# A change to a kernel

A Trainium2 kernel in Tile for eight cores. Each change is traced through the code before it is run; then its result is given, and at the end why.

## The inputs

From the reference program:

~~~python
D_MODEL = 1024
BATCH = 1
SEQ = 1024
DEPTH = 1
CHUNK = 64
N_META = 16
BLOCK = math.gcd(N_META, CHUNK)
N_MIXERS = 2
N_LAYERS_A = (DEPTH + N_MIXERS - 1) // N_MIXERS
N_LAYERS_B = DEPTH // N_MIXERS
EPS = 1e-6
D_FF = 2816
A_HEADS = 8
A_DK = D_MODEL // 2 // A_HEADS
A_DV = D_MODEL // A_HEADS
A_CONV = 4
A_QK = A_HEADS * A_DK
A_V = A_HEADS * A_DV
A_COLS = 2 * A_QK + 2 * A_V + 2 * A_HEADS
B_HEADS = 8
B_DK = 128
B_DV = D_MODEL // B_HEADS
B_F = B_HEADS * B_DK
B_I = B_HEADS * B_DV
B_COLS = 2 * B_F + 2 * B_I
kernel_name = 'hybrid_mlstm_hgrn2_macaron_trunk'
_drawn_inputs = setup_float32
def setup_float32(seed: int = 0) -> dict:
    key = jax.random.key(0)
    ks = jax.random.split(key, 16)
    f32 = jnp.float32
    x = jax.random.normal(ks[0], (BATCH, SEQ, D_MODEL), f32)
    meta_tokens = jax.random.normal(ks[1], (N_META, D_MODEL), f32)
    norm_gains = 1.0 + 0.1 * jax.random.normal(ks[2], (DEPTH, 6, D_MODEL), f32)
    ffn_w_in = jax.random.normal(ks[3], (DEPTH, 2, D_MODEL, 2 * D_FF), f32) * D_MODEL ** -0.5
    ffn_w_out = jax.random.normal(ks[4], (DEPTH, 2, D_FF, D_MODEL), f32) * D_FF ** -0.5
    a_w_in = jax.random.normal(ks[5], (N_LAYERS_A, D_MODEL, A_COLS), f32) * D_MODEL ** -0.5
    a_conv_w = jax.random.normal(ks[6], (N_LAYERS_A, A_CONV, 2 * A_QK), f32) * A_CONV ** -0.5
    a_conv_b = 0.01 * jax.random.normal(ks[7], (N_LAYERS_A, 2 * A_QK), f32)
    i_bias = 0.1 * jax.random.normal(ks[8], (N_LAYERS_A, A_HEADS), f32)
    f_bias_a = jnp.linspace(3.0, 6.0, A_HEADS, dtype=f32)[None, :] + 0.1 * jax.random.normal(ks[9], (N_LAYERS_A, A_HEADS), f32)
    a_gate_b = jnp.concatenate([i_bias, f_bias_a], axis=-1)
    a_w_out = jax.random.normal(ks[10], (N_LAYERS_A, A_V, D_MODEL), f32) * A_V ** -0.5
    b_w_in = jax.random.normal(ks[11], (N_LAYERS_B, D_MODEL, B_COLS), f32) * D_MODEL ** -0.5
    b_f_bias = 0.1 * jax.random.normal(ks[12], (N_LAYERS_B, B_F), f32)
    b_lb_raw = 0.5 * jax.random.normal(ks[13], (DEPTH, B_F), f32)
    b_g_norm = 1.0 + 0.1 * jax.random.normal(ks[14], (N_LAYERS_B, B_I), f32)
    b_w_out = jax.random.normal(ks[15], (N_LAYERS_B, B_I, D_MODEL), f32) * B_I ** -0.5
    return {'x': x, 'meta_tokens': meta_tokens, 'norm_gains': norm_gains, 'ffn_w_in': ffn_w_in,
            'ffn_w_out': ffn_w_out, 'a_w_in': a_w_in, 'a_conv_w': a_conv_w, 'a_conv_b': a_conv_b,
            'a_gate_b': a_gate_b, 'a_w_out': a_w_out, 'b_w_in': b_w_in, 'b_f_bias': b_f_bias,
            'b_lb_raw': b_lb_raw, 'b_g_norm': b_g_norm, 'b_w_out': b_w_out}
def setup_float32(seed=0):
    import zlib
    import numpy as np
    out = dict(_drawn_inputs(seed))
    spreads = {}
    factors = {'a_conv_b': 3.946}
    for name, (base, spread) in spreads.items():
        noise = np.random.default_rng([zlib.crc32(name.encode()), seed]).standard_normal(out[name].shape)
        drawn = base * np.exp(spread * noise) if base else spread * noise
        out[name] = __import__('jax').numpy.asarray(drawn.astype(out[name].dtype))
    for name, factor in factors.items():
        out[name] = (out[name] * factor).astype(out[name].dtype)
    return out
def setup_inputs():
    return {k: jnp.asarray(v).astype(jnp.bfloat16) for k, v in setup_float32(0).items()}
~~~

## The kernel

This version passes the check below. Parts that the changes do not touch are left out, as marked.

~~~python
import contextlib
import math
from concourse import mybir
import concourse.bass as bass
from concourse.libnrt import ArmIdentity
from concourse.replica_groups import get_dma_mask_from_physical
BF = mybir.dt.bfloat16
F32 = mybir.dt.float32
AF = mybir.ActivationFunctionType
ALU = mybir.AluOpType
ET = mybir.EngineType
GROUPS = [list(range(8))]
D = 1024
EPS = 1e-6
KSCALE = 8.0
NEG = -1.0e30
def core_at(arm, logical):
    return next(a.pa for a in (ArmIdentity(k, n=512) for k in range(512))
                if a.logical == logical and a.node_id_4 == arm.node_id_4)
def target(arm):
    return core_at(arm, arm.logical - arm.logical % 8)
def input_shard_spec():
    return {}
def bc(ap, axis, n):
    v = ap.unsqueeze(axis)
    shape = list(v.shape)
    shape[axis] = n
    return v.to_broadcast(shape)
def kernel(tc, ins, outs):
# ... lines 30 to 33 left out
    MT = [128, 128, 96]
    stack = contextlib.ExitStack()
    with stack:
# ... lines 37 to 41 left out
        def bank(name):
            return pp.tile([128, 512], F32, name=name, tag="bank")
# ... lines 44 to 46 left out
        ident = cp.tile([128, 128], BF, name="ident")
        identf = cp.tile([128, 128], F32, name="identf")
        ones_d = cp.tile([128, 128], BF, name="ones_d")
        ones_2d = cp.tile([128, 128], BF, name="ones_2d")
        onesf = cp.tile([128, 128], F32, name="onesf")
        eps = cp.tile([128, 1], F32, name="eps")
        mhalf = cp.tile([128, 1], F32, name="mhalf")
        tiny = cp.tile([128, 1], F32, name="tiny")
        logk = cp.tile([128, 1], F32, name="logk")
        nc.scalar.preload_act_table_set("silu_and_others")
        nc.vector.memset(ones_d[:], 1.0 / D)
        nc.vector.memset(identf[:], 1.0)
        nc.gpsimd.affine_select(identf[:], identf[:], [[-1, 128]], ALU.is_equal, 0.0, base=0, channel_multiplier=1)
        nc.vector.memset(eps[:], EPS)
        nc.vector.memset(mhalf[:], -0.5)
# ... lines 62 to 66 left out
        NR = [8, 8, 6]
        recv = [actp.tile([128, NR[m], 130], BF, name=f"recv{m}") for m in range(3)]
        zr = actp.tile([8, 2, 130], F32, name="zr")
        zq = actp.tile([128, 8, 130], BF, name="zq")
        vr = actp.tile([128, 8, 130], BF, name="vr")
        yr = actp.tile([128, 8, 128], BF, name="yr")
# ... lines 73 to 75 left out
        def exchange(i, dst, src, pattern="R p S f -> S p R f"):
            inc = cc.remote_dma_broadcast_einops(dst, src, remote_sem=cc.sems[i], rearrange=pattern)
            cc.wait_inc(cc.sems[i], inc, acquire=[dst])
        def warm(n):
            w = bank("warm")
            for _ in range(n):
                nc.tensor.matmul(w[:, 0:128], lhsT=ones_d[:], rhs=ones_d[:], start=True, stop=True, skip_group_check=True)
# ... lines 83 to 85 left out
        win0 = sp_.tile([128, 8, 2, 352], BF, name="win0")
        def xtile(name, n=128):
            return sp_.tile([128, 1024], BF, name=name, tag="xt", bufs=8)
        xt = [xtile("x0"), xtile("x1")]
        BL = [(0, 2), (2, 5), (5, 8)]
        BN = [128 * (b - a) + (16 if b == 8 else 0) for a, b in BL]
        u1T = [sp_.tile([128, 8, n], BF, name=f"u1T{i}") for i, n in enumerate(BN)]
# ... lines 93 to 96 left out
        graw = sp_.tile([48, 128], BF, name="graw")
# ... lines 98 to 110 left out
        cw = cp.tile([5, 128], BF, name="cw")
        gb = cp.tile([8, 2], BF, name="gb")
        small = [(xom[0:2], meta[bass.ds(pid * 2, 2), :])]
        for g in range(2):
            small.append((gb[:, g:g + 1], ins["a_gate_b"][0, bass.ds(pid + 8 * g, 1)].partition_broadcast(8)))
        for half in range(2):
            sl = bass.ds(pid * 64 + 512 * half, 64)
            small.append((cw[0:4, 64 * half:64 * half + 64], ins["a_conv_w"][0, :, sl]))
            small.append((cw[4:5, 64 * half:64 * half + 64], ins["a_conv_b"][0:1, sl]))
        wgr = cp.tile([128, 8, 16], BF, name="wgr")
        aw = ins["a_w_in"][0].rearrange("(k p) f -> p k f", p=128)
        nc.sync.dma_start(out=wgr[:], in_=aw[:, :, 3072:3088])
        NW = 23
        last, gate = [], []
        def wload(dst, src):
            i = nc.sync.dma_start(out=dst, in_=src)
            last.append(i)
            if gate:
                tc.add_manual_dep(
                    i.ins, gate.pop().ins.name,
                    mybir.DependencyInfo(mybir.DependencyClass.Sync, mybir.DependencyReason.DATA), reason="gate")
            depth = 3 if 40 < len(last) < 73 else 5
            if len(last) > depth:
                tc.add_manual_dep(
                    i.ins, last[-1 - depth].ins.name,
                    mybir.DependencyInfo(mybir.DependencyClass.Sync, mybir.DependencyReason.DATA), reason="depth")
        def unit(name):
            return wp.tile([128, 2048], BF, name=name, tag="W", bufs=NW)
# ... lines 139 to 155 left out
        for c in range(12):
            w = unit(f"ain{c}")[:].rearrange("p (k f) -> p k f", k=8)
            ain.append(w)
            for hf in range(2):
                wload(w[:, 4 * hf:4 * hf + 4], aw[:, 4 * hf:4 * hf + 4, 256 * c:256 * c + 256])
        g5 = cp.tile([128, 1024], BF, name="g5")
# ... lines 162 to 164 left out
        for q in range(4):
            w = unit(f"aout{q}")[:].rearrange("p (k d) -> p k d", k=2)
            aout.append(w)
            for j in range(2):
                wload(w[:, j], aov[:, 2 * q + j])
# ... lines 170 to 172 left out
        def load_win2(p):
            us = []
            for q in range(2):
                w = unit(f"wi2_{p}_{q}")[:].rearrange("p (k h f) -> p k h f", k=4, h=2)
                us.append(w)
                for h in range(2):
                    wload(w[:, :, h], src2[:, 4 * q:4 * q + 4, h, 256 * p:256 * p + 256])
            win2.append(us)
        def load_wout2(p):
            w = unit(f"wo2_{p}")[:].rearrange("p (f d) -> p f d", f=2)
            wout2.append(w)
            for j in range(2):
                wload(w[:, j], src3[:, 2 * p + j])
# ... lines 186 to 189 left out
        gT = cp.tile([128, 6, 8], F32, name="gT")
        g1h = cp.tile([128, 8], F32, name="g1h")
# ... lines 192 to 194 left out
        def gains():
            nc.vector.tensor_copy(gT[:].rearrange("p a b -> p (a b)"), gpsb[:, 0:48])
            nc.vector.tensor_scalar(g1h[:], gT[:, 1], 0.5, None, ALU.mult)
            nc.vector.tensor_scalar(gT[:, 0], gT[:, 0], math.sqrt(D), None, ALU.mult)
        def norm_a(src, n, split=0):
            ss = work.tile([128, 2], F32, name="ss", bufs=9)
            rs = work.tile([128, 1], F32, name="rs", bufs=9)
            if split:
                sq = work.tile([128, 1024], BF, name="sq", bufs=1)
                nc.scalar.activation(sq[:n, 0:split], src[:, 0:split], AF.Square, accum_out=ss[:n, 0:1])
            if split < 1024:
                sqd = work.tile([128, 1024], BF, name="sqd", tag="xs", bufs=3)
                nc.vector.scalar_tensor_tensor(sqd[:n, split:1024], src[:, split:1024], 1.0, src[:, split:1024],
                                               ALU.mult, ALU.mult, accum_out=ss[:n, 1:2])
            if 0 < split < 1024:
                nc.gpsimd.tensor_scalar(rs[:n], ss[:n, 0:1], ss[:n, 1:2], D * EPS, ALU.add, ALU.add)
            else:
                c = 1 if split == 0 else 0
                nc.gpsimd.tensor_scalar(rs[:n], ss[:n, c:c + 1], D * EPS, None, ALU.add)
            nc.gpsimd.tensor_tensor(rs[:n], rs[:n], mhalf[:n], ALU.pow)
            return rs
        xs, tps = {}, {}
        def scale(t, src, n):
            xs[t] = work.tile([128, 1024], BF, name="xs", tag="xs", bufs=3)
            if t == "m":
                nc.scalar.activation(xs[t][:n], src, AF.Copy, scale=rs[t][:n])
            else:
                nc.vector.tensor_scalar(xs[t][:n], src, rs[t][:n], None, ALU.mult)
        def trans(t, n):
            tp = bank("tp")
            tps[t] = tp[:].bitcast(BF).rearrange("p (k t) -> p k t", k=8)
            for k in range(8):
                nc.tensor.transpose(tps[t][:, k, 0:n], xs[t][:n, 128 * k:128 * k + 128], ident[:n, :n])
        def blk(t):
            return 0 if t < 2 else (1 if t < 5 else 2)
        def evac(t, k0=0, k1=8):
            if t == "m":
                nc.vector.tensor_copy(u1T[2][:, :, 384:400], tps[t][:, :, 0:16])
            else:
                b = blk(t)
                c = 128 * (t - BL[b][0])
                nc.vector.tensor_copy(u1T[b][:, k0:k1, c:c + 128], tps[t][:, k0:k1])
        def sc(t):
            scale(t, xt[t][:], 128)
        def tr(t):
            trans(t, 128)
        def fold(k):
            nc.vector.tensor_scalar(win0[:, k], win0[:, k], gT[:, 0, k:k + 1], None, ALU.mult)
        acts = [actp.tile([128, 8, 130], BF, name=f"act{m}", tag=f"act{m}") for m in range(3)]
        def piece_mm(m, b, pg, pu, k):
            M = MT[m]
            for h, ps in ((0, pg), (1, pu)):
                nc.tensor.matmul(ps[:M, 0:BN[b]], lhsT=win0[:, k, h, 128 * m:128 * m + M], rhs=u1T[b][:, k],
                                 start=(k == 0), stop=(k == 7))
        def piece_ev(m, b, pg, pu):
            s0, s1 = BL[b]
            n = 128 * (s1 - s0)
            M = MT[m]
            sg = work.tile([128, 512], BF, name="sg", bufs=3)
# ... lines 254 to 263 left out
        def b0_mm(k):
            for m in range(3):
                piece_mm(m, 0, *b0[m], k)
        def norm_t(t):
            rs[t] = norm_a(xt[t][:], 128, 1024)
# ... lines 269 to 329 left out
        xoT = cp.tile([128, 8, 130], BF, name="xoT")
# ... lines 331 to 340 left out
        def prep_res(n):
            rg = work.tile([128, 8, 130], BF, name="rg", tag="rg", bufs=1)
            rsq = work.tile([128, 8, 130], BF, name="rsq", tag="rsq", bufs=1)
            return rg, rsq
        def res_sum(rsq, n):
            sp = bank("sa")
            for d in range(8):
                nc.tensor.matmul(sp[:, 0:n], lhsT=ones_d[:], rhs=rsq[:, d, 0:n], start=(d == 0), stop=(d == 7))
            A = work.tile([128, 130], F32, name="A", tag="A", bufs=2)
            return A, lambda: nc.vector.tensor_scalar(A[:, 0:n], sp[:, 0:n], EPS, None, ALU.add)
        YG = [(0, 2), (2, 4), (4, 6), (6, 7), (7, 8)]
        DY = [(j, d - a) for j, (a, b) in enumerate(YG) for d in range(a, b)]
        def post_norm(mm, ybanks, gy, gu, res, rg, A, n, name):
            ysq = work.tile([128, 8, 130], BF, name="ysq", bufs=1)
            yg = work.tile([128, 8, 130], BF, name="yg", bufs=1)
            yx = work.tile([128, 8, 130], BF, name="yx", bufs=1)
            ygq = work.tile([128, 8, 130], BF, name="ygq", bufs=1)
            ygg = work.tile([128, 8, 130], BF, name="ygg", bufs=1)
            sp = bank("sums")
            sq = bank("sumq")
            def sumq(j):
                for d in range(*YG[j]):
                    nc.tensor.matmul(sq[:, 0:n], lhsT=ones_d[:], rhs=ysq[:, d, 0:n],
                                     start=(d == 0), stop=(d == 7), skip_group_check=True)
            def sums(j):
                for i, (st, src) in enumerate(((ones_2d, yx), (ones_d, ygq))):
                    for d in range(*YG[j]):
                        nc.tensor.matmul(sp[:, n * i:n * i + n], lhsT=st[:], rhs=src[:, d, 0:n],
                                         start=(d == 0 and i == 0), stop=(d == 7), skip_group_check=True)
            t = work.tile([128, 8, 130], BF, name="tt", bufs=1)
            ln = work.tile([128, 130], F32, name="ln")
            w = work.tile([128, 130], BF, name="w")
            r = work.tile([128, 130], BF, name="r")
            tq = work.tile([128, 130], F32, name="tq")
            last = len(YG) - 1
            def sl(j):
                return slice(*YG[j])
            def first(j):
                d0, d1 = YG[j]
                v = ybanks[j][:, 0:(d1 - d0) * n].rearrange("p (d t) -> p d t", t=n)
                nc.scalar.activation(ysq[:, sl(j), 0:n], v, AF.Square)
                nc.vector.tensor_tensor(yg[:, sl(j), 0:n], v, bc(gy[:, sl(j)], 2, n), ALU.mult)
            def second(j):
                if j == last:
                    nc.vector.tensor_tensor(ygq[:, sl(j), 0:n], yg[:, sl(j), 0:n], yg[:, sl(j), 0:n], ALU.mult)
                else:
                    nc.scalar.activation(ygq[:, sl(j), 0:n], yg[:, sl(j), 0:n], AF.Square)
                nc.vector.tensor_tensor(yx[:, sl(j), 0:n], yg[:, sl(j), 0:n], res[:, sl(j)], ALU.mult)
                nc.gpsimd.tensor_tensor(ygg[:, sl(j), 0:n], yg[:, sl(j), 0:n], bc(gu[:, sl(j)], 2, n), ALU.mult)
            for j in range(last + 1):
                mm(j)
# ... lines 392 to 406 left out
            nc.vector.scalar_tensor_tensor(tq[:, 0:n], sq[:, 0:n], EPS, A[:, 0:n], ALU.add, ALU.mult)
            def tmul(eng, d0, d1):
                eng.tensor_tensor(t[:, d0:d1, 0:n], rg[:, d0:d1, 0:n], bc(w[:, 0:n], 1, d1 - d0), ALU.mult)
            def tadd(eng, d0, d1):
                eng.tensor_tensor(t[:, d0:d1, 0:n], t[:, d0:d1, 0:n], ygg[:, d0:d1, 0:n], ALU.add)
            s2 = work.tile([128, 130], F32, name="s2")
            tmul(nc.gpsimd, 6, 8)
            tadd(nc.gpsimd, 6, 8)
            tmul(nc.vector, 0, 2)
            tmul(nc.vector, 2, 4)
# ... lines 417 to 424 left out
            ln2 = work.tile([128, 130], F32, name="ln2")
            rho = cp.tile([128, n], BF, name="rho" + name)
# ... lines 427 to 429 left out
            rr = work.tile([128, 130], F32, name="rr")
            nc.scalar.activation(rr[:, 0:n], ln[:, 0:n], AF.Exp, scale=-1.0)
            h = cp.tile([128, 8, n], BF, name="h" + name)
            def h_fn():
                nc.vector.tensor_tensor(h[:], yg[:, :, 0:n], bc(r[:, 0:n], 1, 8), ALU.mult)
                nc.vector.tensor_tensor(h[:], h[:], res, ALU.add)
                A = work.tile([128, 130], F32, name="A", tag="A", bufs=2)
                nc.vector.tensor_tensor(A[:, 0:n], s2[:, 0:n], rr[:, 0:n], ALU.mult)
                return h, A
# ... lines 439 to 441 left out
        mx = mstack.enter_context(tc.sbuf_pool(name="mx", bufs=1, reuse_waits="tile"))
        cmask = mx.tile([128, 128], BF, name="cmask")
        nc.gpsimd.memset(cmask[:], 0.0)
        nc.gpsimd.affine_select(cmask[:], cmask[:], [[1, 128]], ALU.is_ge, -NEG, base=0, channel_multiplier=-1)
        sup8 = mx.tile([8, 8], F32, name="sup8")
        nc.gpsimd.memset(sup8[:], 1.0)
        nc.gpsimd.affine_select(sup8[:], sup8[:], [[1, 8]], ALU.is_gt, 0.0, base=0, channel_multiplier=-1)
        sel8 = mx.tile([8, 8, 128], BF, name="sel8")
        nc.vector.tensor_copy(sel8[:], bc(identf[0:8, 0:8], 2, 128))
        gbf = mx.tile([8, 2], F32, name="gbf")
        nc.vector.tensor_copy(gbf[:], gb[:])
        zero8 = mx.tile([128, 130], F32, name="zero8")
# ... lines 454 to 457 left out
        cwc = mx.tile([128, 5], F32, name="cwc")
        nc.vector.tensor_copy(cwc[:], cwpb[:, 0:5])
        cdiag = mx.tile([128, 4, 128], BF, name="cdiag")
        for j in range(4):
            nc.vector.tensor_scalar(cdiag[:, j], ident[:], cwc[:, j:j + 1], None, ALU.mult)
        v1 = mx.tile([128, 8, 129], BF, name="v1")
        vm = mx.tile([16, 129], BF, name="vm")
        nc.gpsimd.memset(v1[:, :, 128:129], 1.0)
        nc.gpsimd.memset(vm[:, 128:129], 1.0)
        z = mx.tile([128, 3 + 16 + 1024], BF, name="z")
        nc.vector.memset(z[:, 0:3], 0.0)
        yb = [bank(f"yb{j}") for j in range(len(YG))]
        def out1_mm(m, r, d):
            nc.tensor.matmul(
                yb[DY[d][0]][:, 130 * DY[d][1]:130 * DY[d][1] + 130],
                lhsT=wout1[m][r // 2][:, r % 2, 128 * d:128 * d + 128], rhs=recv[m][:, r],
                start=(m == 0 and r == 0 and DY[d][1] == 0), stop=(m == 2 and r == NR[2] - 1), skip_group_check=True)
# ... lines 475 to 484 left out
        wg = cp.tile([128, 8, 16], BF, name="wg")
        nc.vector.tensor_copy(wg[:].rearrange("p k (h g) -> p k h g", g=2), wgr[:].rearrange("p k (g h) -> p k h g", g=2))
        def out1_last(j):
            for r in range(NR[2]):
                for d in range(*YG[j]):
                    out1_mm(2, r, d)
        h1_fn, t1, rho1 = post_norm(out1_last, yb, g1h, gT[:, 2], xoT[:], rg, A1, 130, "1")
        u2 = cp.tile([128, 8, 130], BF, name="u2")
        zg = mx.tile([16, 130], F32, name="zg")
        def gates():
            zg_ps = bank("zg")
            for k in range(8):
                nc.tensor.matmul(zg_ps[0:16, 0:130], lhsT=wg[:, k], rhs=t1[:, k], start=(k == 0), stop=(k == 7))
            nc.vector.tensor_tensor(zg[:], zg_ps[0:16, 0:130], rho1[0:16], ALU.mult)
            exchange(3, zr[:], zg[:], "R (S g) f -> S R g f")
        def proj(dst_ps, c0, j, n, u=u2):
            for k in range(8):
                nc.tensor.matmul(dst_ps, lhsT=ain[c0 + j // 2][:, k, 128 * (j % 2):128 * (j % 2) + 128],
                                 rhs=u[:, k, 0:n], start=(k == 0 and j % 2 == 0), stop=(k == 7), skip_group_check=True)
        gi = mx.tile([8, 130], F32, name="gi")
        gf = mx.tile([8, 130], F32, name="gf")
        ga = mx.tile([8, 130], F32, name="ga")
        lf = mx.tile([8, 130], F32, name="lf")
        bl = mx.tile([8, 130], F32, name="bl")
        al = mx.tile([8, 130], F32, name="al")
        cl = mx.tile([8, 130], F32, name="cl")
        ap = mx.tile([8, 130], F32, name="ap")
        mb = mx.tile([8, 128], F32, name="mb")
        off = mx.tile([8, 2], F32, name="off")
        cx = mx.tile([8, 2], F32, name="cx")
        am = mx.tile([8, 8, 2], F32, name="am")
        dg = mx.tile([8, 2, 8], F32, name="dg")
        Es = mx.tile([128, 16], F32, name="Es")
        Ej = mx.tile([8, 8], F32, name="Ej")
        Ec = mx.tile([8, 1], F32, name="Ec")
        Mr = mx.tile([8, 128], BF, name="Mr")
        Gr = mx.tile([8, 128], BF, name="Gr")
        col = mx.tile([128, 8], F32, name="col")
        amc = mx.tile([16, 1], F32, name="amc")
        ws = mx.tile([128, 8], F32, name="ws")
        wsm = mx.tile([16, 1], F32, name="wsm")
        dec = mx.tile([128, 8], F32, name="dec")
        Gc = mx.tile([128, 8], BF, name="Gc")
        emm = mx.tile([128, 8], F32, name="emm")
        W = mx.tile([128, 8, 128], BF, name="W")
        G = mx.tile([64, 8, 128], BF, name="G")
        id8 = identf[0:8, 0:8]
        E = Es[:, 7:16]
        def copy(eng, dst, src):
            if eng is nc.scalar:
                nc.scalar.activation(dst, src, AF.Copy)
            else:
                eng.tensor_copy(dst, src)
        zs = actp.tile([128, 8, 130], BF, name="zs", tag="act0")
        def qk_mm(b, u):
            ps = bank("qk")
            def mm(k):
                for jj in range(2):
                    j = 2 * b + jj
                    nc.tensor.matmul(ps[:, 130 * jj:130 * jj + 130], lhsT=ain[j // 2][:, k, 128 * (j % 2):128 * (j % 2) + 128],
                                     rhs=u[:, k], start=(k == 0 and jj == 0), stop=(k == 7), skip_group_check=True)
            return ps, mm
        def qk_all(b, u):
            ps, mm = qk_mm(b, u)
            for k in range(8):
                mm(k)
            return ps
        def qk_ev(b, ps, scaled):
            po = 64 * (b // 2)
            h0 = 4 * (b % 2)
            for odd in range(2):
                hs = slice(64 * odd, 64 * odd + 64)
                src = ps[hs, 0:260].rearrange("p (j t) -> p j t", t=130)
                dst = zs[po:po + 64, h0 + odd:h0 + odd + 3:2]
                if scaled:
                    nc.vector.tensor_tensor(dst, src, bc(rho1[hs], 1, 2), ALU.mult)
                else:
                    copy(nc.scalar, dst, src)
        qraw = mx.tile([128, 260], BF, name="qraw")
        def qk_ev_pool(b, ps):
            nc.scalar.activation(qraw[:], ps[:, 0:260], AF.Copy)
            po = 64 * (b // 2)
            h0 = 4 * (b % 2)
            for odd in range(2):
                hs = slice(64 * odd, 64 * odd + 64)
                nc.gpsimd.tensor_tensor(zs[po:po + 64, h0 + odd:h0 + odd + 3:2], qraw[hs].rearrange("p (j t) -> p j t", t=130),
                                        bc(rho1[hs], 1, 2), ALU.mult)
        vs = actp.tile([128, 8, 130], BF, name="vs", tag="act1")
        def v_part(b, eng):
            ps = bank("vp")
            for jj in range(2):
                proj(ps[:, 130 * jj:130 * jj + 130], 4, 2 * b + jj, 130)
            copy(eng, vs[:, 2 * b:2 * b + 2], ps[:, 0:260].rearrange("p (j t) -> p j t", t=130))
        qk0, qk0_mm = qk_mm(0, t1)
        qk1, qk1_mm = qk_mm(1, t1)
        for k in range(4):
            qk0_mm(k)
        for k in range(2):
            qk1_mm(k)
        gates()
        for k in range(4, 8):
            qk0_mm(k)
        for k in range(2, 8):
            qk1_mm(k)
        for d, eng in ((0, nc.vector), (2, nc.vector), (4, nc.gpsimd), (6, nc.gpsimd)):
            eng.tensor_tensor(u2[:, d:d + 2], t1[:, d:d + 2, 0:130], bc(rho1[:], 1, 2), ALU.mult)
        qk2 = qk_all(2, t1)
        qk_ev(0, qk0, True)
        nc.vector.tensor_scalar(gf[:], zr[:, 1], gbf[:, 1:2], None, ALU.add)
        nc.vector.scalar_tensor_tensor(ga[:], gf[:], -1.0, gf[:], ALU.mult, ALU.min)
        nc.scalar.activation(ga[:], ga[:], AF.Exp)
        nc.scalar.activation(ga[:], ga[:], AF.Ln, bias=onesf[0:8, 0:1])
        nc.vector.tensor_scalar(gi[:], zr[:, 0], gbf[:, 0:1], None, ALU.add)
        qk_ev(1, qk1, True)
        nc.vector.scalar_tensor_tensor(lf[:], gf[:], 0.0, ga[:], ALU.min, ALU.subtract)
        nc.vector.tensor_tensor_scan(bl[:, 0:128], lf[:, 0:128], zero8[0:8, 0:128], 0.0, ALU.add, ALU.add)
        nc.vector.tensor_tensor_scan(bl[:, 128:130], lf[:, 128:130], zero8[0:8, 128:130], 0.0, ALU.add, ALU.add)
        qk_ev_pool(2, qk2)
        nc.vector.tensor_tensor(al[:], gi[:], bl[:], ALU.subtract)
        nc.vector.tensor_tensor_scan(cl[:, 2:130], al[:, 0:128], al[:, 0:128], NEG, ALU.max, ALU.max)
        nc.vector.tensor_tensor_scan(cl[:, 0:2], al[:, 128:130], al[:, 128:130], NEG, ALU.max, ALU.max)
        qk_ev(3, qk_all(3, u2), False)
        exchange(4, zq[:], zs[:])
        v_part(0, nc.scalar)
        offp = bank("offp")
        nc.tensor.matmul(offp[0:8, 1:2], lhsT=sup8[:], rhs=bl[:, 127:128], start=True, stop=False, skip_group_check=True)
        nc.tensor.matmul(offp[0:8, 1:2], lhsT=onesf[0:8, 0:8], rhs=bl[:, 129:130], start=False, stop=True, skip_group_check=True)
        nc.tensor.matmul(offp[0:8, 0:1], lhsT=sup8[:], rhs=bl[:, 129:130], start=False, stop=True, skip_group_check=True)
        nc.vector.tensor_copy(off[:], offp[0:8, 0:2])
        nc.vector.tensor_tensor(cx[:], cl[:, 1:130:128], off[:], ALU.subtract)
        nc.vector.tensor_tensor(dg[:], bc(id8, 1, 2), bc(cx[:], 2, 8), ALU.mult)
        nc.vector.tensor_scalar(ap[:, 0:128], al[:, 0:128], off[:, 1:2], None, ALU.subtract)
        nc.vector.tensor_scalar(ap[:, 128:130], al[:, 128:130], off[:, 0:1], None, ALU.subtract)
        nc.vector.tensor_tensor(am[:], bc(ap[:, 128:130], 1, 8), bc(id8, 2, 2), ALU.mult)
        v_part(1, nc.scalar)
        ep = bank("ep")
        nc.tensor.matmul(ep[:, 0:16], lhsT=onesf[0:8, :], rhs=dg[:].rearrange("p a b -> p (a b)"), start=True, stop=True, skip_group_check=True)
        nc.vector.tensor_tensor_scan(Es[:], ep[:, 0:16], zero8[:, 0:16], 0.0, ALU.max, ALU.max)
        nc.vector.scalar_tensor_tensor(Ej[:], E[0:8, 0:8], 1.0, id8, ALU.mult, ALU.mult, accum_out=Ec[:])
        nc.vector.tensor_scalar(Mr[:], cl[:, 2:130], off[:, 1:2], Ec[:], ALU.subtract, ALU.max)
        nc.vector.scalar_tensor_tensor(mb[:], bl[:, 0:128], off[:, 1:2], Mr[:], ALU.add, ALU.add)
        nc.scalar.activation(Gr[:], Mr[:], AF.Exp, scale=-1.0, bias=Ec[:])
        v_part(2, nc.scalar)
        colp = bank("colp")
        nc.tensor.transpose(colp[:, 0:8], ap[:, 0:128], identf[0:8, 0:8])
        nc.tensor.transpose(colp[:, 8:16], mb[:], identf[0:8, 0:8])
        nc.tensor.transpose(colp[:].bitcast(BF)[:, 128:136], Gr[:], ident[0:8, 0:8])
        nc.tensor.matmul(colp[0:16, 32:33], lhsT=am[:].rearrange("p a b -> p (a b)"), rhs=onesf[0:8, 0:1], start=True, stop=True, skip_group_check=True)
        nc.vector.tensor_copy(col[:], colp[:, 0:8])
        nc.vector.tensor_copy(amc[:], colp[0:16, 32:33])
        nc.vector.tensor_copy(Gc[:], colp[:].bitcast(BF)[:, 128:136])
        nc.vector.tensor_tensor(ws[:], col[:], E[:, 1:9], ALU.subtract)
        nc.vector.tensor_tensor(wsm[:], amc[:], E[0:16, 0:1], ALU.subtract)
        nc.vector.tensor_tensor(dec[:], E[:, 0:8], E[:, 1:9], ALU.subtract)
        nc.scalar.activation(emm[:], colp[:, 8:16], AF.Exp, scale=-1.0, bias=logk[:])
        nc.scalar.activation(ws[:], ws[:], AF.Exp)
        nc.scalar.activation(wsm[:], wsm[:], AF.Exp)
        nc.scalar.activation(dec[:], dec[:], AF.Exp)
        nc.scalar.preload_act_table_set("silu_and_others")
        nc.vector.tensor_copy(z[:, 3:19].rearrange("p (r j) -> p r j", j=2), zq[:, :, 128:130])
        for hf, eng in enumerate((nc.vector, nc.gpsimd)):
            eng.tensor_copy(z[:, 19 + 512 * hf:531 + 512 * hf].rearrange("p (r t) -> p r t", r=4), zq[:, 4 * hf:4 * hf + 4, 0:128])
        v_part(3, nc.vector)
        exchange(5, vr[:], vs[:])
        mps = []
        def w_mask(hf):
            mp = bank("mp")
            mps.append(mp)
            nc.tensor.matmul(mp[:], lhsT=ident[:], rhs=bc(cmask[:], 1, 4), start=True, stop=False, skip_group_check=True)
        def w_mm(hf):
            for c in range(4):
                nc.tensor.matmul(mps[hf][:, 128 * c:128 * c + 128], lhsT=sel8[:, 4 * hf + c], rhs=Mr[:],
                                 start=False, stop=True, skip_group_check=True)
        def w_exp(hf):
            for c in range(4):
                nc.scalar.activation(W[:, 4 * hf + c], mps[hf][:, 128 * c:128 * c + 128], AF.Exp, scale=-1.0,
                                     bias=col[:, 4 * hf + c:4 * hf + c + 1])
        qT = mx.tile([64, 8, 128], BF, name="qT")
        kT = mx.tile([64, 16 + 1024], BF, name="kT")
        qg = mx.tile([64, 8, 128], BF, name="qg")
        def conv(dst_ps, n, t0):
            for j in range(4):
                nc.tensor.matmul(dst_ps, lhsT=cdiag[:, j], rhs=z[:, t0 + j:t0 + j + n], start=(j == 0), stop=(j == 3))
        sgo = actp.tile([128, 8, 128], BF, name="sgo", tag="sgo")
        ogs = {}
        def og_half(j):
            b, jj = divmod(j, 2)
            if b not in ogs:
                ogs[b] = bank("og")
            proj(ogs[b][:, 128 * jj:128 * jj + 128], 8, j, 128)
        def og_ev(b):
            nc.scalar.activation(sgo[:, 2 * b:2 * b + 2].rearrange("p a t -> p (a t)"), ogs[b][:, 0:256], AF.Tanh, scale=0.5)
        cps = [bank("cps0"), bank("cps1")]
        cpm = bank("cpm")
        conv(cps[0][:], 512, 16)
        conv(cpm[:, 0:16], 16, 0)
        gp = bank("gp")[:].bitcast(BF)
        for c in range(8):
            nc.tensor.transpose(gp[0:64, 128 * c:128 * c + 128], Gc[:, c:c + 1].to_broadcast([128, 64]), ident[:])
        conv(cps[1][:], 512, 528)
        for hf in range(2):
            nc.scalar.activation(kT[:, 16 + 512 * hf:528 + 512 * hf], cps[hf][64:128], AF.Silu, bias=cwc[64:128, 4:5])
            if hf == 0:
                nc.scalar.activation(kT[:, 0:16], cpm[64:128, 0:16], AF.Silu, bias=cwc[64:128, 4:5])
            nc.scalar.activation(qT[:, 4 * hf:4 * hf + 4].rearrange("p c t -> p (c t)"), cps[hf][0:64], AF.Silu, bias=cwc[0:64, 4:5])
        nc.scalar.preload_act_table_set("exp_and_others")
        h1, A2 = h1_fn()
        rg = prep_res(128)[0]
        nc.gpsimd.tensor_tensor(rg[:, :, 0:128], h1[:, :, 0:128], bc(gT[:, 4], 2, 128), ALU.mult)
        nc.vector.tensor_copy(G[:].rearrange("p c t -> p (c t)"), gp[0:64, :])
        vmt = mx.tile([128, 16], BF, name="vmt")
        kw = mx.tile([128, 8, 64], BF, name="kw")
        kwm = mx.tile([16, 64], BF, name="kwm")
        PT = mx.tile([128, 8, 128], BF, name="PT")
        S = [mx.tile([64, 129], F32, name=f"S{c}") for c in range(8)]
        Sb = mx.tile([64, 8, 129], BF, name="Sb")
        ktps = [bank("ktp0")[:].bitcast(BF), bank("ktp1")[:].bitcast(BF)]
        vtp = bank("vtp")[:].bitcast(BF)
        mt = bank("mt")
        mtb = mt[:].bitcast(BF)
        dps = []
        ogs[0] = bank("og")
        sps = []
        def kt_part(hf):
            for c in range(4):
                i = 4 * hf + c
                nc.tensor.transpose(ktps[hf][:, 64 * c:64 * c + 64], kT[:, 16 + 128 * i:144 + 128 * i], ident[0:64, 0:64])
        def kw_part(hf):
            hs = slice(4 * hf, 4 * hf + 4)
            nc.vector.tensor_tensor(kw[:, hs], ktps[hf][:, 0:256].rearrange("p (c f) -> p c f", c=4), bc(ws[:, hs], 2, 64), ALU.mult)
        def vt_part(hf):
            for c in range(4 * hf, 4 * hf + 4):
                nc.tensor.transpose(vtp[:, 128 * c:128 * c + 128], vr[:, c, 0:128], ident[:])
        def v1_part(hf, eng):
            copy(eng, v1[:, 4 * hf:4 * hf + 4, 0:128], vtp[:, 512 * hf:512 * hf + 512].rearrange("p (c f) -> p c f", c=4))
        def score(hf):
            sp = bank("sp")
            for c in range(4 * hf, 4 * hf + 4):
                nc.tensor.matmul(sp[:, 128 * (c % 4):128 * (c % 4) + 128], lhsT=kT[:, 16 + 128 * c:144 + 128 * c], rhs=qT[:, c],
                                 start=(c % 4 == 0), stop=True, skip_group_check=True)
            return sp
        def pt_part(hf):
            hs = slice(4 * hf, 4 * hf + 4)
            nc.vector.tensor_tensor(PT[:, hs], sps[hf][:].rearrange("p (c t) -> p c t", c=4), W[:, hs], ALU.mult)
        def qg_part(hf):
            hs = slice(4 * hf, 4 * hf + 4)
            nc.gpsimd.tensor_tensor(qg[:, hs], qT[:, hs], G[:, hs], ALU.mult)
        def dview(c):
            if c in (-1, 6):
                o = 128 if c < 0 else 257
                return mt[0:64, o:o + 129]
            return dps[c // 3][0:64, 129 * (c % 3):129 * (c % 3) + 129]
        def delta(c):
            if c in (0, 3):
                dps.append(bank("dp"))
            lhsT, rhs = (kwm[:], vm[:]) if c < 0 else (kw[:, c], v1[:, c])
            nc.tensor.matmul(dview(c), lhsT=lhsT, rhs=rhs, start=(c in (-1, 0, 3)), stop=True, skip_group_check=True)
        def state(c):
            last = c == 7
            dst = Sb[:, c] if last else S[c][:]
            if c == 0:
                nc.vector.tensor_copy(dst, dview(-1))
            else:
                nc.vector.scalar_tensor_tensor(dst, S[c - 1][:], dec[0:64, c - 1:c], dview(c - 1), ALU.mult, ALU.add)
        def state_b(c):
            nc.scalar.activation(Sb[:, c], S[c][:], AF.Copy)
        qg_part(0)
        qg_part(1)
        kt_part(0)
        ktm = ktps[0][0:16, 256:320]
        nc.tensor.transpose(ktm, kT[:, 0:16], ident[0:64, 0:64])
        kw_part(0)
        nc.vector.tensor_scalar(kwm[:], ktm, wsm[:], None, ALU.mult)
        nc.vector.tensor_copy(vmt[:].rearrange("p (r j) -> p r j", j=2), vr[:, :, 128:130])
        vt_part(0)
        vt_part(1)
        w_mask(0)
        nc.tensor.transpose(mtb[0:16, 0:128], vmt[:], ident[:])
        kt_part(1)
        v1_part(0, nc.vector)
        nc.vector.tensor_copy(vm[:, 0:128], mtb[0:16, 0:128])
        kw_part(1)
        for c in range(-1, 3):
            delta(c)
        w_mm(0)
        state(0)
        v1_part(1, nc.vector)
        state_b(0)
        sps.append(score(0))
        sps.append(score(1))
        for c in range(3, 7):
            delta(c)
        w_mask(1)
        w_mm(1)
        og_half(0)
        og_half(1)
        w_exp(0)
        state(1)
        state(2)
        state_b(1)
        state_b(2)
        w_exp(1)
        state(3)
        pt_part(0)
        state(4)
        state(5)
        for c in range(3, 6):
            state_b(c)
        yT = actp.tile([128, 8, 128], BF, name="yT", tag="act0")
        ytok = mx.tile([128, 8, 128], BF, name="ytok")
        den = mx.tile([128, 8], F32, name="den")
        grp = [(0, 3), (3, 6), (6, 8)]
        ops = []
        def out_mm(*gs):
            for g in gs:
                op = bank("op")
                ops.append(op)
                for c in range(*grp[g]):
                    o = 129 * (c - grp[g][0])
                    nc.tensor.matmul(op[:, o:o + 129], lhsT=PT[:, c], rhs=v1[:, c],
                                     start=(o == 0), stop=False, skip_group_check=True)
            for g in gs:
                for c in range(*grp[g]):
                    o = 129 * (c - grp[g][0])
                    nc.tensor.matmul(ops[g][:, o:o + 129], lhsT=qg[:, c], rhs=Sb[:, c],
                                     start=False, stop=True, skip_group_check=True)
        def out_ev(g):
            c0, c1 = grp[g]
            n = c1 - c0
            ov = ops[g][:, 0:129 * n].rearrange("p (c f) -> p c f", f=129)
            dv = den[:, c0:c1]
            yield nc.vector.scalar_tensor_tensor(dv, ov[:, :, 128], -1.0, emm[:, c0:c1], ALU.mult, ALU.max)
            yield nc.vector.tensor_tensor(dv, dv, ov[:, :, 128], ALU.max)
            yield nc.vector.reciprocal(dv, dv)
            if g < 2:
                for c in range(c0, c1):
                    nc.scalar.activation(ytok[:, c], ov[:, c - c0, 0:128], AF.Copy, scale=den[:, c:c + 1])
                yield
            yield nc.vector.tensor_tensor(ytok[:, c0:c1], ov[:, :, 0:128], bc(dv, 2, 128), ALU.mult)
        yt_last = []
        def out_tp(g):
            c0, c1 = grp[g]
            ytpb = bank("ytp")[:].bitcast(BF).rearrange("p (c t) -> p c t", c=8)
            for c in range(c0, c1):
                nc.tensor.transpose(ytpb[:, c], ytok[:, c], ident[:])
            if g == 1:
                yt_last.append(nc.scalar.activation(yT[:, c0:c1], ytpb[:, c0:c1], AF.Copy))
            else:
                nc.vector.tensor_copy(yT[:, c0:c1], ytpb[:, c0:c1])
        out_mm(0)
        og_half(2)
        ev0, ev1, ev2 = out_ev(0), out_ev(1), out_ev(2)
        state(6)
        state_b(6)
        pt_part(1)
        next(ev0)
        state(7)
        next(ev0)
        next(ev0)
        next(ev0)
        out_mm(1, 2)
        for _ in range(4):
            next(ev1)
            next(ev2)
        og_ev(0)
        og_half(3)
        out_tp(0)
        og_half(4)
        out_tp(2)
        out_tp(1)
        exchange(6, yr[:], yT[:])
        gate.extend([yt_last[-1]] * 2)
        load_wout2(2)
        for p in range(3, 11):
            load_win2(p)
            load_wout2(p)
        og_ev(1)
        og_half(5)
        og_ev(2)
        og_half(6)
        og_half(7)
        og_ev(3)
        def sig(b):
            bs = slice(2 * b, 2 * b + 2)
            nc.vector.tensor_scalar(sgo[:, bs], sgo[:, bs], 0.5, 0.5, ALU.mult, ALU.add)
        sig(0)
        sig(1)
        sig(2)
        sig(3)
        mstack.close()
        fx = stack.enter_context(tc.sbuf_pool(name="fx", bufs=1, reuse_waits="tile"))
        nc.scalar.preload_act_table_set("natural_log_exp_and_others")
        yo = actp.tile([128, 8, 128], BF, name="yo", tag="act1")
        for k in range(8):
            nc.vector.tensor_tensor(yo[:, k], yr[:, k], sgo[:, k], ALU.mult)
        ob = [bank(f"ob{j}") for j in range(len(YG))]
        def out_proj(j):
            for k in range(8):
                for d in range(*YG[j]):
                    o = 128 * DY[d][1]
                    nc.tensor.matmul(ob[j][:, o:o + 128], lhsT=aout[k // 2][:, k % 2, 128 * d:128 * d + 128],
                                     rhs=yo[:, k], start=(k == 0 and o == 0), stop=(k == 7), skip_group_check=True)
        h2_fn, t3, rho3 = post_norm(out_proj, ob, gT[:, 3], gT[:, 4], h1[:, :, 0:128], rg, A2, 128, "2")
        nc.scalar.preload_act_table_set("silu_and_others")
        h2, _ = h2_fn()
        act2 = fx.tile([128, 22, 128], BF, name="act2")
        y2 = [bank("y2a"), bank("y2b"), bank("y2c")]
        YC = [slice(0, 512), slice(512, 768), slice(768, 1024)]
        def in2(p):
            pg, pu = bank("pg2"), bank("pu2")
            for k in range(8):
                for f in range(2):
                    for h, ps in ((0, pg), (1, pu)):
                        nc.tensor.matmul(ps[:, 128 * f:128 * f + 128], lhsT=win2[p][k // 4][:, k % 4, h, 128 * f:128 * f + 128],
                                         rhs=t3[:, k, 0:128], start=(k == 0 and f == 0), stop=(k == 7), skip_group_check=True)
            gr = work.tile([128, 2, 128], BF, name="gr")
            ur = work.tile([128, 2, 128], BF, name="ur")
            rho = bc(rho3[:], 1, 2)
            nc.vector.tensor_tensor(gr[:], pg[:, 0:256].rearrange("p (f t) -> p f t", f=2), rho, ALU.mult)
            nc.vector.tensor_tensor(ur[:], pu[:, 0:256].rearrange("p (f t) -> p f t", f=2), rho, ALU.mult)
            nc.scalar.activation(gr[:], gr[:], AF.Silu)
            nc.vector.tensor_tensor(act2[:, 2 * p:2 * p + 2], gr[:], ur[:], ALU.mult)
        def out2(p, banks=range(3)):
            for b in banks:
                for f in range(2):
                    nc.tensor.matmul(y2[b][:, 0:YC[b].stop - YC[b].start], lhsT=act2[:, 2 * p + f], rhs=wout2[p][:, f, YC[b]],
                                     start=(p == 0 and f == 0), stop=(p == 10 and f == 1))
        h2t = fx.tile([128, 1024], BF, name="h2t")
        fa = [fx.tile([128, 1024], BF, name=f"fa{r}") for r in range(7)]
        for f in fa:
            nc.gpsimd.memset(f[:], 0.0)
        stack_cc.close()
        cc2 = stack.enter_context(tc.collective(replica_groups=GROUPS, shared_outs=[f[:] for f in fa], sems=14))
        nc.vector.tensor_scalar(g5[:], g5[:], 0.5, None, ALU.mult)
        for p in range(11):
            in2(p)
            if p == 2:
                h2p = bank("h2p")
                h2pb = h2p[:].bitcast(BF)
                for k in range(8):
                    nc.tensor.transpose(h2pb[:, 128 * k:128 * k + 128], h2[:, k], ident[:])
                nc.vector.tensor_copy(h2t[:], h2pb)
            if p >= 2:
                out2(p - 2)
        nc.scalar.preload_act_table_set("natural_log_exp_and_others")
        for b in range(3):
            out2(9, (b,))
            out2(10, (b,))
        ss2 = fx.tile([128, 3], F32, name="ss2")
        rs2 = fx.tile([128, 1], F32, name="rs2")
        fin = fx.tile([128, 1024], BF, name="fin")
        y5 = fx.tile([128, 1024], BF, name="y5")
        def fin_sq(b):
            n = YC[b].stop - YC[b].start
            sq = work.tile([128, 1024], BF, name="sq", bufs=1)
            nc.scalar.activation(sq[:, 0:n], y2[b][:, 0:n], AF.Square, accum_out=ss2[:, b:b + 1])
        def fin_y5(b):
            nc.vector.tensor_tensor(y5[:, YC[b]], y2[b][:, 0:YC[b].stop - YC[b].start], g5[:, YC[b]], ALU.mult)
        fin_sq(0)
        fin_y5(0)
        fin_sq(1)
        fin_y5(1)
        fin_sq(2)
        nc.vector.reduce_sum(rs2[:], ss2[:], axis=mybir.AxisListType.X)
        nc.scalar.activation(rs2[:], rs2[:], AF.Ln, scale=1.0 / D, bias=eps[:])
        nc.scalar.activation(rs2[:], rs2[:], AF.Exp, scale=-0.5)
        fin_y5(2)
        sl = [slice(0, 640), slice(640, 1024)]
        nc.vector.tensor_scalar(fin[:, sl[0]], y5[:, sl[0]], rs2[:], None, ALU.mult)
        nc.scalar.activation(fin[:, sl[1]], y5[:, sl[1]], AF.Copy, scale=rs2[:])
        for hf in range(2):
            nc.vector.tensor_tensor(fin[:, sl[hf]], fin[:, sl[hf]], h2t[:, sl[hf]], ALU.add)
        ranks = range(1, 8)
        for arm in tc.SwitchCoreId([ET.Pool]):
            rank = arm.logical % 8
            if rank:
                to = target(arm)
                for i in range(2):
                    cc2.remote_dma(fa[rank - 1][:, sl[i]], fin[:, sl[i]], remote_sem=cc2.sems[7 * i + rank - 1], pid=to.pnc,
                                   routing_id=to.rid, dma_engine_mask=get_dma_mask_from_physical(arm.pa.phys, to.phys))
            else:
                cc2.wait_entry_barrier(synchronizes=[f[:] for f in fa])
                for i in range(2):
                    for r in ranks:
                        mask = get_dma_mask_from_physical(core_at(arm, arm.logical + r).phys, arm.pa.phys)
                        cc2.wait_inc(cc2.sems[7 * i + r - 1], mask.bit_count(), acquire=[fa[r - 1][:, sl[i]]])
        for i in range(2):
            nc.sync.dma_start(out=out[0:128, sl[i]], in_=fin[:, sl[i]])
        for i in range(2):
            for r in ranks:
                (nc.scalar if r % 2 else nc.sync).dma_start(out=out[128 * r:128 * r + 128, sl[i]], in_=fa[r - 1][:, sl[i]])
        manual.close()
~~~

## The check

Each version is built for the chip and then run in the instruction-level simulator with its race detector on. The run must end, and the outputs must be finite and agree with the reference within bounds. A version can fail by a data race, a semaphore race, a deadlock, NaN or inf, wrong values, a read of memory that it has not written, or a refusal by the build. The simulator fills memory that was never written with NaN and refuses most reads of bytes that still belong to an earlier tile. Tile gives a tile its slot at its first write; tiles of one tag take their slots in the order in which the code first writes them, while other ready work may be reordered; a deadlock over slots is found when the kernel is built.

## Change 1, to the kernel above

~~~diff
--- before.py
+++ after.py
@@ -723,9 +723,13 @@
                 nc.tensor.matmul(sp[:, 128 * (c % 4):128 * (c % 4) + 128], lhsT=kT[:, 16 + 128 * c:144 + 128 * c], rhs=qT[:, c],
                                  start=(c % 4 == 0), stop=True, skip_group_check=True)
             return sp
-        def pt_part(hf):
-            hs = slice(4 * hf, 4 * hf + 4)
-            nc.vector.tensor_tensor(PT[:, hs], sps[hf][:].rearrange("p (c t) -> p c t", c=4), W[:, hs], ALU.mult)
+        spb = mx.tile([128, 4, 128], BF, name="spb")
+        def pt_part0():
+            nc.scalar.activation(spb[:].rearrange("p c t -> p (c t)"), sps[0][:], AF.Copy)
+            nc.gpsimd.tensor_tensor(PT[:, 0:4], spb[:], W[:, 0:4], ALU.mult)
+        def pt_part1(c):
+            nc.vector.tensor_tensor(PT[:, c:c + 2], sps[1][:, 128 * (c - 4):128 * (c - 2)].rearrange("p (c t) -> p c t", c=2),
+                                    W[:, c:c + 2], ALU.mult)
         def qg_part(hf):
             hs = slice(4 * hf, 4 * hf + 4)
             nc.gpsimd.tensor_tensor(qg[:, hs], qT[:, hs], G[:, hs], ALU.mult)
@@ -746,8 +750,8 @@
                 nc.vector.tensor_copy(dst, dview(-1))
             else:
                 nc.vector.scalar_tensor_tensor(dst, S[c - 1][:], dec[0:64, c - 1:c], dview(c - 1), ALU.mult, ALU.add)
-        def state_b(c):
-            nc.scalar.activation(Sb[:, c], S[c][:], AF.Copy)
+        def state_b(c, eng=nc.scalar):
+            copy(eng, Sb[:, c], S[c][:])
         qg_part(0)
         qg_part(1)
         kt_part(0)
@@ -769,26 +773,27 @@
         w_mm(0)
         state(0)
         v1_part(1, nc.vector)
-        state_b(0)
+        state_b(0, nc.gpsimd)
         sps.append(score(0))
-        sps.append(score(1))
         for c in range(3, 7):
             delta(c)
         w_mask(1)
         w_mm(1)
+        sps.append(score(1))
         og_half(0)
         og_half(1)
         w_exp(0)
         state(1)
         state(2)
-        state_b(1)
-        state_b(2)
+        state_b(1, nc.gpsimd)
+        state_b(2, nc.gpsimd)
+        pt_part0()
         w_exp(1)
         state(3)
-        pt_part(0)
         state(4)
         state(5)
-        for c in range(3, 6):
+        state(6)
+        for c in range(3, 7):
             state_b(c)
         yT = actp.tile([128, 8, 128], BF, name="yT", tag="act0")
         ytok = mx.tile([128, 8, 128], BF, name="ytok")
@@ -832,13 +837,11 @@
             else:
                 nc.vector.tensor_copy(yT[:, c0:c1], ytpb[:, c0:c1])
         out_mm(0)
-        og_half(2)
         ev0, ev1, ev2 = out_ev(0), out_ev(1), out_ev(2)
-        state(6)
-        state_b(6)
-        pt_part(1)
+        state(7)
+        pt_part1(4)
+        pt_part1(6)
         next(ev0)
-        state(7)
         next(ev0)
         next(ev0)
         next(ev0)
@@ -847,6 +850,7 @@
             next(ev1)
             next(ev2)
         og_ev(0)
+        og_half(2)
         og_half(3)
         out_tp(0)
         og_half(4)
~~~

### Trace

1. Hunks in order.
 - (a) `pt_part(hf)` is replaced by `pt_part0` and `pt_part1(c)`. The first uses a new tile `spb` [128,4,128] BF in `mx` (1 KiB per partition), a ScalarE copy and a GpSimd product into `PT[:, 0:4]`. The second does two chunks on VectorE.
 - (b) `state_b` takes an engine; it writes `Sb[:, c]` through `copy`.
 - (c) `state_b(0..2)` go to GpSimd. `score(1)` moves behind `w_mm(1)`, so bank tile `sp` no. 2 moves behind `dp` no. 2 and `mp` no. 2. `pt_part0()` goes before `w_exp(1)`. `state(6)` and `state_b(6)` move up.
 - (d) `og_half(2)` leaves its place after `out_mm(0)`. `state(7)` and `pt_part1(4)`, `pt_part1(6)` now stand before the first `next(ev0)`.
 - (e) `og_half(2)` returns after `og_ev(0)`.

2. Hunk (a), first half. `spb[:].rearrange("p c t -> p (c t)")` is [128,512], and `sps[0][:]` is a whole [128,512] F32 bank. `score(0)` writes c = 0..3 at columns 0, 128, 256, 384, so all 512 columns are written. ScalarE may read PSUM, and the output is in SBUF. The product reads `spb[:]` and `W[:, 0:4]`, both SBUF, and writes SBUF `PT`. The Trainium skill's PSUM page bars GpSimd from PSUM; no operand of `nc.gpsimd.tensor_tensor(PT[:, 0:4], spb[:], W[:, 0:4], ALU.mult)` is there. All three shapes are [128,4,128].

3. Is `W[:, 0:4]` written before that product? `w_exp(0)` writes `W[:, 4 * hf + c]` for c = 0..3 and is coded before `pt_part0()`. Is `sps[0]` present? `sps.append(score(0))` stands earlier. The reads follow the writes under the same names, so Tile sees each dependence: ScalarE to GpSimd through `spb`, PE to ScalarE through `sps[0]`.

4. Do values suffer? The score is rounded to BF before the product instead of after; `PT` is BF already. That is one added rounding of about 2^-9 relative on half of the chunks, of the same kind as `qraw`, rounded before its product. Masked positions multiply a finite score by a W driven to exp of about -1e30, namely 0, so no inf times 0 arises.

5. Hunk (a), second half, by numbers. `pt_part1(4)`: source columns 128*0 to 128*2 = 0:256, target `PT[:, 4:6]`, `W[:, 4:6]`. `pt_part1(6)`: columns 256:512, target `PT[:, 6:8]`. In `score(1)` c = 4 lies at 128*(4 % 4) = 0 and c = 7 at 384, so the chunks match. Together with `PT[:, 0:4]`, all eight are covered. One PSUM input on VectorE is within the rule; `W` is SBUF.

6. Hunk (b). `copy(nc.gpsimd, Sb[:, c], S[c][:])` takes the else branch, `eng.tensor_copy`. `S[c]` is an `mx` tile of [64,129] F32, `Sb` is `mx` BF, so GpSimd touches only SBUF. The default `nc.scalar` takes the activation branch as before. Does anything read `Sb[:, 0]` before it is written? `out_mm(0)` reads `Sb[:, c]` for c = 0..2 as `rhs`, after all three `state_b` calls in code. The GpSimd instructions added do not read what another Q7 core wrote in a preceding Pool instruction: `state_b` reads VectorE's `S`, and `pt_part0` reads ScalarE's tiles. Partition ranges map straight through.

7. Hunk (c), states. `state(6)` reads `S[5]`, `dec[0:64, 5:6]` and `dview(5)` = `dps[1]` columns 258:387. `state(5)` stands just before, and `delta(5)` ran in `for c in range(3, 7)`. Then `state_b` for c = 3, 4, 5, 6 writes `Sb[:, 3:7]`. `state(7)` reads `S[6]` and `dview(6)`, which is `mt` columns 257:386, and writes `Sb[:, 7]` directly. So columns 0..7 of `Sb` are each written once: GpSimd 0..2, ScalarE 3..6, VectorE 7. `out_mm(1, 2)` reads 3..7 after all of them.

8. Accumulation flags of the moved `score(1)`: it has a bank of its own; c = 4 has `start=True`, which clears the bits of the bank, and c = 5..7 overwrite because their columns are clear. The placement among `mp` and `dp` matmuls is in other banks, so no clear crosses. In `delta(6)` the start is False, with `mt` bits cleared by `delta(-1)` on the same 64 partitions; that pair is untouched.

9. Bank slots. The count of slots of tag "bank" is left out; one tile fills one bank, so at most 8. New first-write order: ktp0, vtp, mp0, mt, ktp1, dp0, sp0, dp1, mp1, sp1, og0, op0, op1, op2, og1, ytp, og2, ytp, ytp. Last readers: ktp0 `kw_part(0)` and `kwm`; vtp `v1_part(1)`; ktp1 `kw_part(1)`; all are VectorE work with no later PE need. At sp1 the possible holders are mp0, mt, dp0, sp0, dp1, mp1: six, and sp1 makes seven; og0 makes eight.

10. Can op0 obtain a ninth place? mp0 is freed by `w_exp(0)`, dp0 by `state(3)`, sp0 by the ScalarE copy in `pt_part0`, mp1 by `w_exp(1)`, dp1 by `state(6)`. None of them waits for op0. mt is freed by `state(7)`, which now stands before the first `next(ev0)`, so VectorE does not meet an op0 reader ahead of it. sp1 is freed by `pt_part1(6)`, also before that reader. At op1 and op2 the code-order holders are og0, op0, op1, op2, so pressure falls compared with the old order.

11. Queue order check for a cycle. ScalarE: `w_exp(0)`, `spb` copy, `w_exp(1)`, `state_b(3..6)`; these wait on PE's `w_mm`, `score(0)` and VectorE's `state`. VectorE: `state(1)` to `state(6)`, then `state(7)` and `pt_part1`, waiting on deltas, `score(1)` and `w_exp(1)`. GpSimd: `state_b(0..2)`, then the product, waiting on VectorE and ScalarE. PE meets `out_mm(0)` after all of those inputs are issued. No edge goes back from `op0` into them, which settles hang for the printed order.

12. Hunks (d) and (e). `og_half(2)` is j = 2: `divmod(2, 2)` = (1, 0), so it creates `ogs[1]` with `start` at k = 0. `og_half(3)` follows on columns 128:256 with start False, after the clear. `og_ev(1)` reads both later. `og_ev(0)` needs only halves 0 and 1. At the last ytp tile the worst holders are og0, og1, ytp, og2, ytp, ytp: six, since the op banks are freed by the `ytok` writers before.

13. Generators: `ev0` has `next` once, then three times, so four, ending at the bare `yield` after the ScalarE copies. `ev1` and `ev2` still get four, the latter including its VectorE product. The counts hold.

14. Space: `spb` adds 1024 bytes in `mx`. The other pools' makeup is partly left out, so no total can be formed. Closing of `mx` at `mstack.close()` comes after `spb`'s last reader in code.

15. Weighing. The riskiest new access is GpSimd's product into `PT[:, 0:4]`, whose score must leave PSUM first; `nc.scalar.activation(spb[:]..., sps[0][:], AF.Copy)` closes it. The bank order stays free of cycles because none of the instructions that free mp0, dp0, sp0, mp1 and dp1 waits for op0. What remains is unseen SBUF room for 1 KiB. The forecast is a pass.

Verdict before the run: it passes the check (chance of passing: 90 in 100).

### Result

The version passed the check.

## Why change 1 passed

A near version read memory that it had not written, or went out of bounds:

~~~text
concourse.bass_interp.WorkerFailure: Worker process crashed during simulation: 1 (exit code 1), 2 (exit code 1), 3 (exit code 1), 4 (exit code 1), 5 (exit code 1), 6 (exit code 1), 7 (exit code 1), 8 (exit code 1)
Worker 1 raised RuntimeError: Attempt to read data for sbuf tensor S6_1385 (id: 207) accessed memory that's potentially conflicting with
- u1T1_171 (line 92, id: 26)
(The other workers' errors are in this exception's `raised`, and on stderr.)
~~~

From that version to this one:

~~~diff
--- before.py
+++ after.py
@@ -793,7 +793,7 @@
         state(4)
         state(5)
+        state(6)
         for c in range(3, 7):
             state_b(c)
-        state(6)
         yT = actp.tile([128, 8, 128], BF, name="yT", tag="act0")
         ytok = mx.tile([128, 8, 128], BF, name="ytok")
~~~

The place most easily broken is the pair of chunk 6. This change pulls `state(6)` and `state_b(6)` forward. `state_b(6)` became the last trip of `for c in range(3, 7):`, and it copies `S[6]` into `Sb[:, 6]`. Only `state(6)` writes `S[6]`, from `S[5]` and `dview(5)`. The printed order `state(4)`, `state(5)`, `state(6)`, then the loop, gives each copy an earlier writer in code, so Tile has a read after a write to order.

The near version differs only in putting `state(6)` behind the loop. There the trip c = 6 reads `S[6]` with no write before it. Its message names the tensor, `S6_1385`, and says that the read touched memory potentially conflicting with `u1T1_171`, an earlier tile. The deciding rule is the check's: a tile takes its slot at its first write, and most reads of bytes that still belong to an earlier tile are refused, as this copy of `S[6]` was.

The kernel before the change was protected by `state(6)` directly followed by `state_b(6)` after `out_mm(0)`.

Further down, `state(7)` and both `pt_part1` calls stand before the first `next(ev0)`, so in code order VectorE reaches the last readers of `mt` and `sp` no. 2 before it waits on `op0`.

On a chip. No chip run of this version is shown, and a pass in the simulator leaves that open.

The trace in hindsight. The forecast was right. Step 7 decided it: it sets `state(6)` before the copies for c = 3 to 6 and gives `Sb` columns 0 to 7 one writer each. Step 15 named another access, the GpSimd product into `PT[:, 0:4]`, as the riskiest; the near version's run points at `S[6]`, which step 7 had covered.

The words "instead of after" in step 4 are false: the product is still rounded into `PT`, so the rounding before it is added and not moved, as that step's next sentences say.

Steps 9, 10 and 12 rested on an unprinted count of "bank" slots, and step 14 on unprinted pool sizes. The pass settles that the build found space for `spb` and no cycle over slots, and that the extra BF rounding in step 4 stays within the bounds.

To carry over. When a change moves producers and extends a loop of copies, check for the last trip of the loop that the tile it reads is first written on an earlier line, here `state(6)` before `state_b(6)`.
